# A change to a kernel

A Trainium2 kernel in raw Bass. Each change is traced through the code before it is run; then its result is given, and at the end why.

## The inputs

From the reference program:

~~~python
D_MODEL = 1024
BATCH = 1
SEQ = 512
DEPTH = 2
ATT_HEAD_DIM = 64
ATT_DIM = D_MODEL // 2
ATT_HEADS = ATT_DIM // ATT_HEAD_DIM
Q_BLOCK = 128
CONV_DIM = D_MODEL // 2
CONV_WIDTH = 3
POOL_WINDOWS = (2, 4, 8, 16)
N_POOL_GROUPS = len(POOL_WINDOWS)
POOL_DIM = D_MODEL // 2
POOL_GROUP_DIM = POOL_DIM // N_POOL_GROUPS
N_BRANCHES = 3
BRANCH_DIM = D_MODEL // 2
IN_COLS = 3 * ATT_DIM + 3 * CONV_DIM + POOL_DIM + N_BRANCHES * D_MODEL
PEER_HEADS = 8
N_KEYS = 128
N_EXPERTS = N_KEYS * N_KEYS
PEER_QUERY_DIM = 256
PEER_HALF_DIM = PEER_QUERY_DIM // 2
PEER_TOPK = 16
PEER_TOKEN_CHUNK = 128
PLE_DIM = 256
RMS_EPS = 1e-6
kernel_name = "hybrid_stickbreak_conv_pool_peer"
_drawn_inputs = setup_inputs
def setup_inputs(seed: int = 0) -> dict:
    key = jax.random.key(seed)
    ks = jax.random.split(key, 20)
    def nrm(k, shape, scale):
        return jax.random.normal(k, shape, jnp.float32) * scale
    return {
        "x": nrm(ks[0], (BATCH, SEQ, D_MODEL), 1.0),
        "p": nrm(ks[1], (DEPTH, BATCH, SEQ, PLE_DIM), 1.0),
        "norm_mix": 1.0 + nrm(ks[2], (DEPTH, D_MODEL), 0.02),
        "w_in": nrm(ks[3], (DEPTH, D_MODEL, IN_COLS), D_MODEL ** -0.5),
        "q_norm": 1.0 + nrm(ks[4], (DEPTH, ATT_HEAD_DIM), 0.02),
        "k_norm": 1.0 + nrm(ks[5], (DEPTH, ATT_HEAD_DIM), 0.02),
        "conv_w": nrm(ks[6], (DEPTH, CONV_WIDTH, CONV_DIM), CONV_WIDTH ** -0.5),
        "pool_w": nrm(ks[7], (DEPTH, N_POOL_GROUPS, POOL_GROUP_DIM, POOL_GROUP_DIM), POOL_GROUP_DIM ** -0.5),
        "pool_scale": 1.0 + nrm(ks[8], (DEPTH, POOL_DIM), 0.02),
        "w_branch": nrm(ks[9], (DEPTH, N_BRANCHES, BRANCH_DIM, D_MODEL), BRANCH_DIM ** -0.5),
        "w_out": nrm(ks[10], (DEPTH, D_MODEL, D_MODEL), D_MODEL ** -0.5),
        "norm_ffn": 1.0 + nrm(ks[11], (DEPTH, D_MODEL), 0.02),
        "w_query": nrm(ks[12], (DEPTH, D_MODEL, PEER_HEADS * PEER_QUERY_DIM), D_MODEL ** -0.5),
        "sub_keys": nrm(ks[13], (DEPTH, PEER_HEADS, 2, N_KEYS, PEER_HALF_DIM), PEER_HALF_DIM ** -0.5),
        "expert_u": nrm(ks[14], (DEPTH, N_EXPERTS, D_MODEL), D_MODEL ** -0.5),
        "expert_v": nrm(ks[15], (DEPTH, N_EXPERTS, D_MODEL), PEER_HEADS ** -0.5),
        "norm_ple": 1.0 + nrm(ks[16], (DEPTH, D_MODEL), 0.02),
        "w_ple_gate": nrm(ks[17], (DEPTH, D_MODEL, D_MODEL), D_MODEL ** -0.5),
        "w_ple_proj": nrm(ks[18], (DEPTH, PLE_DIM, D_MODEL), PLE_DIM ** -0.5),
    }
def setup_inputs(seed=0):
    import zlib
    import numpy as np
    out = dict(_drawn_inputs(seed))
    spreads = {}
    factors = {'q_norm': 4.365, 'k_norm': 4.07, 'pool_scale': 2.696, 'norm_ple': 32.829}
    for name, (base, spread) in spreads.items():
        noise = np.random.default_rng([zlib.crc32(name.encode()), seed]).standard_normal(out[name].shape)
        drawn = base * np.exp(spread * noise) if base else spread * noise
        out[name] = __import__('jax').numpy.asarray(drawn.astype(out[name].dtype))
    for name, factor in factors.items():
        out[name] = (out[name] * factor).astype(out[name].dtype)
    return out
~~~

## The kernel

This version passes the check below. Parts that the changes do not touch are left out, as marked.

~~~python
import concourse.bass as bass
from concourse import mybir
from contextlib import ExitStack, contextmanager
P = 128
D, SEQ, DEPTH = 1024, 512, 2
DC = D // P
DH, SCALE_ROOT = 64, 8.0
NBLK = SEQ // P
PAIRS = 4
GROUPS = 4
NB = 3
HP, NK, TOPK = 16, 128, 16
# ... lines 13 to 15 left out
RING, RAW, AHEAD = 8, 4, 4
# ... lines 17 to 25 left out
N_U = N_QRY + HP
N_V = N_U + NK
N_PT = N_V + NK
N_PLE = N_PT + 4
# ... lines 30 to 73 left out
class Steps:
    def __init__(self, eng, sem, passed):
        self.eng, self.sem, self.base, self.k, self.passed = eng, sem, 0, 0, passed
    def link(self, ins, apart=False):
        self.k += 1
        ins.then_inc(self.sem, 1)
        self.eng.wait_ge(self.sem, self.base + self.k)
        if apart:
            self.eng.sem_inc(self.passed, 1)
    @contextmanager
    def loop(self, trips, per, start=0):
# ... lines 85 to 90 left out
def trunk_kernel(nc, xT, stream, keys, vec, out):
    f32, f32r, u32 = mybir.dt.float32, mybir.dt.float32r, mybir.dt.uint32
# ... lines 93 to 101 left out
    def sb(name, off, shape, dt=f32):
        return nc.alloc_sbuf_tensor_at(name, shape, dt, offset=off)
    KB = 1024
    o_h, o_c, o_raw, o_ring, o_x = area(16 * KB), area(4 * KB), area(16 * KB), area(64 * KB), area(32 * KB)
    o_r, o_t, o_b = area(32 * KB), area(19 * KB), area(24 * KB)
# ... lines 107 to 113 left out
    tri_r = sb("tri_r", o_c + 1536, [P, P], f32r)
    ones_r = sb("ones_r", o_c + 2048, [P, P], f32r)
# ... lines 116 to 121 left out
    lo = [sb(f"lo{i}", o_ring + 8 * KB * i + 4 * KB, [P, 1024], f32r) for i in range(RING)]
    xh = sb("xh", o_x, [P, DC, SEQ], f32r)
    xl = sb("xl", o_x + 16 * KB, [P, DC, SEQ], f32r)
    brh = sb("brh", o_x, [P, 2, GROUPS, SEQ], f32r)
    brl = sb("brl", o_x + 16 * KB, [P, 2, GROUPS, SEQ], f32r)
    sq = sb("sq", o_t + 39 * KB, [P, 2, SEQ])
    sqs = sb("sqs", o_t + 36 * KB, [P, SEQ])
    rs = [sb("rs_mix", o_t + 16 * KB, [P, SEQ]), sb("rs_ffn", o_t + 36 * KB + 512, [P, SEQ]), sb("rs_ple", o_t + 8 * KB, [P, SEQ])]
    rs2 = sb("rs2", o_t + 12800, [P, SEQ])
    rsT = sb("rsT", o_c + 3776, [P, NBLK])
    xn = [sb(f"xn{c}", o, [P, SEQ]) for c, o in enumerate(
# ... lines 133 to 156 stand in the diff
    ml = sb("ml", o_r + 32 * KB, [P, DC, SEQ], f32r)
    keyhl = sb("keyhl", o_r, [P, HP, 2, NK], f32r)
    qh = sb("qh", o_r + 16 * KB, [P, 2, SEQ], f32r)
    ql = sb("ql", o_r + 20 * KB, [P, 2, SEQ], f32r)
    keyraw = sb("keyraw", o_r + 24 * KB, [P, HP, NK])
    SC = sb("SC", o_t, [P, NBLK, HP, NK])
    tabs = sb("tabs", o_t + 32 * KB, [P, 2, M])
    S2 = sb("S2", o_r, [P, HP, NK])
    eqj = sb("eqj", o_r, [P, PH, TOPK, TOPK])
    cand = sb("cand", o_r + 8 * KB, [P, PH, TOPK, TOPK])
    eqi = sb("eqi", o_r + 8 * KB, [P, PH, TOPK, TOPK])
    cand2 = sb("cand2", o_r, [P, PH, TOPK * TOPK])
    o_s = o_r + 16 * KB
    hv = sb("hv", o_s, [P, HP, TOPK])
    hx = sb("hx", o_s + KB, [P, HP, TOPK], u32)
    hxf = sb("hxf", o_s + 2 * KB, [P, HP, TOPK])
    tv = sb("tv", o_s + 3 * KB, [P, PH, TOPK])
    tx = sb("tx", o_s + 3 * KB + 512, [P, PH, TOPK], u32)
    txa = sb("txa", o_s + 4 * KB, [P, 2, PH, TOPK], u32)
    txf = sb("txf", o_s + 5 * KB, [P, 2, PH, TOPK])
    ex = sb("ex", o_s + 6 * KB, [P, PH, TOPK])
    ssum = sb("ssum", o_t + 38 * KB, [P, 2, PH])
    slot3 = sb("slot3", o_s + 6 * KB + 512, [P, 3, PH, TOPK])
    found = sb("found", o_r + 16 * KB, [P, 2, 2, 4, NK], f32r)
    LB = sb("LB", o_r + 24 * KB, [P, 2, 4, 2, NK], f32r)
    gates = sb("gates", o_t + 35 * KB, [P, 2, M], f32r)
    eo = sb("eo", o_t + 39 * KB, [P, 2, SEQ])
    stage = [sb("stage0", o_t, [P, NK, TB]), sb("stage1", o_r, [P, NK, TB])]
    cell = [sb(f"cell{i}", o_r + 512 * i, [P, PH, TOPK]) for i in range(4)]
    celli = [sb(f"celli{i}", o_r + 2 * KB + 512 * i, [P, PH, TOPK], u32) for i in range(2)]
    tail_h = sb("tail_h", o_t + 36 * KB + 512, [P, SLOTS], u32)
    tail_v = sb("tail_v", o_t + 37 * KB, [P, SLOTS], u32)
    tail_g = sb("tail_g", o_t + 37 * KB + 512, [P, SLOTS])
    ah = sb("ah", o_r, [P, 2, EG, M], f32r)
    al = sb("al", o_r + 12 * KB, [P, 2, EG, M], f32r)
    af = sb("af", o_r + 24 * KB, [P, EG, M])
    gb = sb("gb", o_t, [P, 2, NTB, EG * TB])
    eb = sb("eb", o_t + 12 * KB, [P, 2, EG, M])
# ... lines 195 to 198 left out
    vout = sb("vout", o_r, [P, MT, D])
    ge = sb("ge", o_t + 16 * KB, [P, 2, SEQ])
    pj = sb("pj", o_t + 20 * KB, [P, DC, SEQ])
    ctx = ExitStack()
    with ctx:
        banks = ctx.enter_context(nc.psum_tensor("banks", [P, 8, SEQ], f32))
# ... lines 205 to 210 stand in the diff
        raw_in = [sem(f"raw_in{i}") for i in range(RAW)]
        hi_split = sem("hi_split")
        lo_split = sem("lo_split")
        tile_done = sem("tile_done")
# ... lines 215 to 224 left out
        xn_ready, xh_ready, xl_ready, x_read = sem("xn_ready"), sem("xh_ready"), sem("xl_ready"), sem("x_read")
        rs_ready, rs_turned = sem("rs_ready"), sem("rs_turned")
        gate_scaled, ple_scaled, pj_out = sem("gate_scaled"), sem("ple_scaled"), sem("pj_out")
        ple_added = sem("ple_added")
# ... lines 229 to 237 stand in the diff
        sc_high = sem("sc_high")
        keys_hi, keys_lo, qh_ready, scores_out, sc_ready = sem("keys_hi"), sem("keys_lo"), sem("qh_ready"), sem("scores_out"), sem("sc_ready")
        top_ready, ex_ready, slots_ready, turned, tabs_ready = sem("top_ready"), sem("ex_ready"), sem("slots_ready"), sem("turned"), sem("tabs_ready")
        found_ready = sem("found_ready")
        hot_ready, hot_added, gates_low = sem("hot_ready"), sem("hot_added"), sem("gates_low")
        hot_used = sem("hot_used")
        staged = sem("staged")
        table_out = [sem("table_out0"), sem("table_out1")]
# ... lines 246 to 252 stand in the diff
        def late_bank(m):
            return bank[(1, 0, 7, 3)[m - EARLY_PJ]]
        def apart(eng):
            eng.sem_inc(passed, 1)
# ... lines 257 to 262 left out
        def _(sp):
            def load(n, at):
                for r in range(RAW):
                    sp.wait_ge(lo_split, n + (r + 1))
                    sp.dma_start(raw[r][:, :], stream[bass.ds(at + r, 1), :, :].rearrange("a p n -> (a p) n"))\
                      .then_inc(raw_in[r], 16)
            with sp.Fori(0, DEPTH) as l:
# ... lines 270 to 278 left out
                for z, at in enumerate((1, 3, 5, 6)):
# ... lines 280 to 288 left out
        def _(pool):
            steps = Steps(pool, pool_step, passed)
# ... lines 291 to 297 left out
            for r in (0, DH):
                steps.link(pool.memset(headones[r:r + DH, r:r + DH], 1.0))
# ... lines 300 to 303 left out
            def keep_later(buf, sb_, done):
                d = buf[sb_][:, 0:P]
                pool.affine_select(out=d, in_=d, compare_op=ALU.is_gt, fill=0.0,
                                   base=0, pattern=[[1, P]], channel_multiplier=-1).then_inc(done, 1)
            def gather_squares(o):
                pool.wait_ge(sq_ready, o * DC + 2)
                pool.tensor_tensor(sqs[:, :], sq[:, 0, :], sq[:, 1, :], ALU.add).then_inc(sq_used, 2)
                for c in range(2, DC - 1):
                    pool.wait_ge(sq_ready, o * DC + c + 1)
                    pool.wait_ge(sq_used, 2 + o * DC + c)
                    pool.tensor_tensor(sqs[:, :], sqs[:, :], sq[:, c % 2, :], ALU.add).then_inc(sq_used, 1)
# ... lines 315 to 330 stand in the diff
                    pool.wait_ge(hi_split, n + 1)
                    pool.tensor_tensor(lo[k % RING][:, :], raw[k % RAW][:, :], hi[k % RING][:, :].bitcast(f32),
                                       ALU.subtract).then_inc(lo_split, 1)
# ... lines 334 to 338 left out
                def cells(q):
                    apart(pool)
                    pool.indirect_dma_start(hval[:, q:q + 1], None, early_cells,
                                            bass.IndirectOffsetOnAxis(tail_h[:, q:q + 1], 0)).then_inc(h_in[q // 4 % 2], 16)
                def rows(j):
# ... lines 344 to 346 left out
                    pool.indirect_dma_start(vrow[j % 4][:, :], None, stream_rows,
                                            bass.IndirectOffsetOnAxis(tail_v[:, j:j + 1], 0)).then_inc(vrow_in[j % 4], 16)
                pool.wait_ge(tail_ready, l + 1)
                pool.wait_ge(tile_done, RING + l * T + N_V)
# ... lines 351 to 363 left out
        def _(act):
# ... lines 365 to 371 left out
            def split(l, k, i=0):
                n, turn = number(l, k, i)
                w = width(k)
                act.wait_ge(raw_in[k % RAW], turn * 16 + 16)
                act.wait_ge(tile_done, n + 1)
                act.activation(hi[k % RING][:, 0:w], raw[k % RAW][:, 0:w], ACT.Copy).then_inc(hi_split, 1)
# ... lines 378 to 386 left out
            def round_h(l, k, c):
                gain = vt[:, bass.ds(l * (3 * DC) + C_GAIN + k * DC + c, 1)]
                act.activation(xh[:, c, :], hT[:, c, :], ACT.Copy, scale=gain).then_inc(xh_ready, 1)
# ... lines 390 to 406 left out
            act.activation(tri_r[:, :], negtri[:, :], ACT.Copy).then_inc(signs_ready, 1)
            act.activation(ones_r[:, :], negones[:, :], ACT.Copy).then_inc(signs_ready, 1)
            with act.Fori(0, DEPTH) as l:
                root(l, 0)
                act.wait_ge(scale_ready, l + 1)
                act.activation(rs2[:, :], rs[0][:, :], ACT.Square).then_inc(square_ready, 1)
                with act.Fori(0, PAIRS) as b:
                    s2 = l * (2 * PAIRS) + b * 2
                    act.wait_ge(dve_evac, 4 + l * V_ALL + b * 8 + 1)
                    act.activation(ksq[:, :], qb[:, :], ACT.Square).then_inc(qk_sq, 1)
                    split(l, 4, b)
                    act.wait_ge(qk_ssq, s2 + 1)
                    act.activation(qrs[:, :], bank[2][:, :], ACT.Sqrt, bias=vt[:, C_QEPS:C_QEPS + 1])\
                       .then_inc(qk_root, 1)
                    act.wait_ge(dve_evac, 4 + l * V_ALL + b * 8 + 2)
                    act.activation(ksq[:, :], kb[:, :], ACT.Square).then_inc(qk_sq, 1)
                    split(l, 5, b)
                    act.wait_ge(qk_ssq, s2 + 2)
                    act.activation(ksq[:, :], bank[3][:, :], ACT.Sqrt, scale=1.0 / DH, bias=vt[:, C_EPS:C_EPS + 1])\
# ... lines 426 to 453 stand in the diff
                def squash(j, m):
                    act.wait_ge(gate_scaled, 2 + l * (NB * DC) + j * DC + m + 1)
                    g = G3[:, bass.ds(j, 1), m, :].rearrange("p a t -> p (a t)")
# ... lines 457 to 464 left out
                for c in range(GROUPS):
                    act.wait_ge(x_read, l * X_READ + (NB - 1) * (DC - 1) + c + 1)
                    act.activation(brh[:, 0, c, :], BR[:, 0, c, :], ACT.Copy).then_inc(br_hi, 1)
                squash(NB - 1, DC - 1)
                split(l, N_GATE + DC - 1 + AHEAD, NB - 1)
                for j in range(NB):
                    if j == 1:
                        act.wait_ge(tile_done, RING + l * T + N_BR)
                    if j == 2:
                        act.wait_ge(tile_done, RING + l * T + N_BR + DC // 2)
                    for c in range(GROUPS if j else 0):
                        act.activation(brh[:, j % 2, c, :], BR[:, j, c, :], ACT.Copy).then_inc(br_hi, 1)
# ... lines 477 to 479 left out
                for m in range(DC):
# ... lines 481 to 483 left out
                    act.activation(mh[:, m, :], G3[:, 0, m, :], ACT.Copy).then_inc(mix_hi, 1)
# ... lines 485 to 489 left out
                act.wait_ge(tile_done, RING + l * T + N_QRY)
# ... lines 491 to 493 left out
                act.activation(keyhl[:, :, 0, :], keyraw[:, :, :], ACT.Copy).then_inc(keys_hi, 1)
                def take_scores(l, k):
                    act.wait_ge(scores_out, l * HP + k + 1)
                    for z in range(2):
                        part = bank[score_bank(k) + z][:, :].rearrange("p (c h k) -> p c h k", h=2, k=NK)
                        out = act.activation(SC[:, z * 2:z * 2 + 2, k, :], part[:, :, 0, :], ACT.Copy)
                    out.then_inc(sc_high, 1)
                def round_xn(c):
# ... lines 502 to 504 left out
                    act.activation(xh[:, c, :], xn[c][:, :], ACT.Copy).then_inc(xh_ready, 1)
                for k in range(HP):
# ... lines 507 to 509 left out
                    act.wait_ge(tile_done, RING + l * T + N_QRY + k + 1)
                    act.activation(qh[:, k % 2, :], bank[k % 2][:, :], ACT.Copy).then_inc(qh_ready, 1)
# ... lines 512 to 522 left out
                def dense_gelu(k, row, i=0):
                    e = k - N_U
                    act.wait_ge(tile_done, RING + l * T + i * 8 + k + 1)
# ... lines 526 to 535 left out
                def exponents(c):
                    act.wait_ge(top_ready, l * NBLK + c + 1)
                    act.activation(ex[:, :, :], ex[:, :, :], ACT.Exp, scale=rsT[:, c:c + 1]).then_inc(ex_ready, 1)
# ... lines 539 to 654 left out
        def _(dve):
# ... lines 656 to 660 left out
            dve.sem_inc(pv_taken, 1)
# ... lines 662 to 665 left out
            def split(l, k, i=0):
                n, _ = number(l, k, i)
                w = width(k)
                dve.wait_ge(hi_split, n + 1)
                dve.tensor_tensor(lo[k % RING][:, 0:w], raw[k % RAW][:, 0:w],
                                  hi[k % RING][:, 0:w].bitcast(f32), ALU.subtract).then_inc(lo_split, 1)
            def inverse(l, k):
                dve.wait_ge(root_ready, l * 3 + k + 1)
                ins = dve.reciprocal(rs[k][:, :], rs[k][:, :])
                link(ins)
            def low_h(l, k, c, n):
                gain = vt[:, bass.ds(l * (3 * DC) + C_GAIN + k * DC + c, 1)]
                dve.wait_ge(xh_ready, n + c + 1)
                dve.scalar_tensor_tensor(xl[:, c, :], hT[:, c, :], gain, xh[:, c, :].bitcast(f32),
                                         ALU.mult, ALU.subtract).then_inc(xl_ready, 1)
# ... lines 681 to 690 left out
            with steps.loop(DEPTH, DVE_LAYER) as l:
# ... lines 692 to 695 left out
                with steps.loop(PAIRS, DVE_PAIR) as b:
                    n0 = l * T + b * 8 + RING
                    s1 = l * PAIRS + b
                    def taken(n):
                        dve.wait_ge(dve_evac, 4 + l * V_ALL + b * 8 + n)
                    dve.wait_ge(tile_done, n0 + 1)
                    dve.tensor_tensor(qb[:, :], bank[0][:, :], rs[0][:, :], ALU.mult).then_inc(dve_evac, 1)
                    split(l, 4, b)
                    dve.wait_ge(tile_done, n0 + 2)
                    dve.tensor_tensor(kb[:, :], bank[1][:, :], rs[0][:, :], ALU.mult).then_inc(dve_evac, 1)
                    dve.wait_ge(qk_root, s1 * 2 + 1)
                    link(dve.reciprocal(qrs[:, :], qrs[:, :]))
                    dve.scalar_tensor_tensor(qb[:, :], qb[:, :], vt[:, bass.ds(l + C_QG, 1)], qrs[:, :],
                                             ALU.mult, ALU.mult).then_inc(qk_ready, 1)
                    dve.wait_ge(tile_done, n0 + 3)
                    dve.tensor_tensor(vT[:, :], bank[4][:, :], rs[0][:, :], ALU.mult).then_inc(dve_evac, 1)
                    dve.wait_ge(qk_root, s1 * 2 + 2)
                    link(dve.reciprocal(ksq[:, :], ksq[:, :]))
# ... lines 714 to 739 stand in the diff
                            link(dve.tensor_tensor(pw[:, w + 1, 16:], pw[:, w, 16:], pw[:, w, 16 - (1 << w):16 + SEQ - (1 << w)],
                                                   ALU.add))
                        total = pw[:, bass.ds(b + 1, 1), :].rearrange("p a t -> p (a t)")
                        link(dve.scalar_tensor_tensor(pv[:, :], total[:, 16:], vt[:, bass.ds(b + C_WIN, 1)], pw[:, 0, 16:],
# ... lines 744 to 760 stand in the diff
                    dve.wait_ge(tile_done, n0 + 6)
                    dve.tensor_tensor(uc[:, 2:2 + SEQ], bank[0][:, :], ccb[:, :], ALU.mult).then_inc(dve_evac, 1)
                    taken(6)
                    y = BR[:, 1, bass.ds(b, 1), :].rearrange("p a t -> p (a t)")
# ... lines 765 to 781 stand in the diff
                    dve.wait_ge(tile_done, RING + l * T + N_GATE + j * 8 + m + 1)
                    dve.tensor_tensor(G3[:, bass.ds(j, 1), m, :].rearrange("p a t -> p (a t)"), bank[4 + m % 2][:, :],
                                      rs[0][:, :], ALU.mult).then_inc(gate_scaled, 1)
# ... lines 785 to 788 left out
                def branch_low(j):
                    for c in range(GROUPS):
                        dve.wait_ge(br_hi, (l * NB + j) * GROUPS + c + 1)
                        dve.tensor_tensor(brl[:, j % 2, c, :], BR[:, j, c, :], brh[:, j % 2, c, :].bitcast(f32), ALU.subtract)\
                           .then_inc(br_lo, 1)
                def mixed_low(m):
                    dve.wait_ge(mix_hi, l * DC + m + 1)
                    dve.tensor_tensor(ml[:, m, :], G3[:, 0, m, :], mh[:, m, :].bitcast(f32), ALU.subtract).then_inc(mix_lo, 1)
# ... lines 797 to 803 left out
                for j in range(NB):
                    for m in range(DC):
                        k = j * (DC // 2) + m // 2
                        if m % 2:
                            dve.wait_ge(tile_done, RING + l * T + N_BR + k + 1)
                        else:
                            dve.wait_ge(half_out, l * (NB * DC // 2) + k + 1)
                        dve.tensor_tensor(G3[:, j, m, :], G3[:, j, m, :], bank[m % 2][:, :], ALU.mult).then_inc(dve_evac, 1)
# ... lines 812 to 817 left out
                        if j:
                            dve.wait_ge(dve_evac, 4 + l * V_ALL + V_BR + j * DC + m + 1)
                            add = dve.tensor_tensor(G3[:, 0, m, :], G3[:, 0, m, :], G3[:, j, m, :], ALU.add)
                            if j == 1:
                                link(add)
                            else:
                                add.then_inc(mix_ready, 1)
# ... lines 825 to 827 left out
                for m in range(DC):
                    dve.wait_ge(tile_done, RING + l * T + N_OUT + m + 1)
                    dve.tensor_tensor(hT[:, m, :], hT[:, m, :], bank[m % 2][:, :], ALU.add).then_inc(dve_evac, 1)
# ... lines 831 to 835 left out
                dve.tensor_tensor(keyhl[:, :, 1, :], keyraw[:, :, :], keyhl[:, :, 0, :].bitcast(f32), ALU.subtract).then_inc(keys_lo, 1)
                def low_xn(c):
                    dve.wait_ge(xh_ready, l * (4 * DC) + 2 * DC + c + 1)
                    dve.tensor_tensor(xl[:, c, :], xn[c][:, :], xh[:, c, :].bitcast(f32), ALU.subtract).then_inc(xl_ready, 1)
                def take_scores(k):
                    dve.wait_ge(sc_high, l * HP + k + 1)
                    for z in range(2):
                        part = bank[score_bank(k) + z][:, :].rearrange("p (c h k) -> p c h k", h=2, k=NK)
                        out = dve.tensor_tensor(SC[:, z * 2:z * 2 + 2, k, :], SC[:, z * 2:z * 2 + 2, k, :], part[:, :, 1, :], ALU.add)
                    out.then_inc(sc_ready, 1)
                for k in range(HP):
# ... lines 847 to 859 left out
                    if 3 <= k < 3 + DC:
                        c = k - 3
                        dve.scalar_tensor_tensor(xn[c][:, :], hT[:, c, :], vt[:, bass.ds(l * (3 * DC) + C_GAIN + DC + c, 1)],
                                                 rs[1][:, :], ALU.mult, ALU.mult).then_inc(xn_ready, 1)
# ... lines 864 to 929 left out
                def one_hots(n):
                    u, cut = n % 2, slice(n * 4, n * 4 + 4)
                    dve.wait_ge(hot_used, l * QUADS + (n + 1))
                    two = [P, 2, 4, NK]
# ... lines 934 to 1028 left out
                def add_values(c):
                    dve.wait_ge(turned_back, l * DC + c + 1)
                    dve.tensor_tensor(hT[:, c, :], hT[:, c, :], bank[2 * c % 6 + c // 3 % 2][:, :], ALU.add).then_inc(dve_evac, 1)
# ... lines 1032 to 1055 left out
                for m in range(DC):
# ... lines 1057 to 1059 left out
                    dve.wait_ge(tile_done, RING + l * T + N_PLE + m + 1)
                    dve.tensor_tensor(ge[:, m % 2, :], bank[4 + m % 2][:, :], rs[2][:, :], ALU.mult).then_inc(ple_scaled, 1)
# ... lines 1062 to 1066 left out
                    dve.tensor_tensor(hT[:, m, :], hT[:, m, :], pj[:, m, :], ALU.add).then_inc(ple_added, 1)
# ... lines 1068 to 1074 left out
        def _(pe):
            pe.sem_inc(tile_done, RING)
# ... lines 1077 to 1079 left out
            def three(out_ap, w, mov_h, mov_l, first, last):
                slot, a = w
                for i, (st, mv) in enumerate(((hi, mov_h), (hi, mov_l), (lo, mov_h))):
                    ins = pe.matmul(out_ap, st[slot][:, a:a + P], mv, start=first and i == 0, stop=last and i == 2)
                return ins
            def dense(l, k, out_ap, mov, i=0, after=None, half=None, late=None, signal=False):
                if half != 1:
                    pe.wait_ge(lo_split, RAW + l * T + i * 8 + k + 1)
                for c in range(DC) if half is None else range(half * DC // 2, (half + 1) * DC // 2):
                    if late is not None and c == DC - 1:
                        last_sums(late)
                    if after is not None:
                        pe.wait_ge(after[0], after[1] + c + 1)
                    ins = three(out_ap, (k % RING, c * P), mov[0][:, c, :], mov[1][:, c, :], c == 0, c == DC - 1)
                    if signal and c < DC - 1:
                        ins.then_inc(x_read, 1)
                if half != 0:
                    ins.then_inc(tile_done, 1)
            def last_sums(o):
                pe.wait_ge(sq_used, 2 + o * DC + DC - 1)
                pe.matmul(bank[6][:, :], ones[:, :], sqs[:, :], start=True, stop=False, skip_group_check=True)
                pe.wait_ge(sq_ready, o * DC + DC)
                pe.matmul(bank[6][:, :], ones[:, :], sq[:, 1, :], start=False, stop=True,
                          skip_group_check=True).then_inc(sq_used, 1)
            with pe.Fori(0, DEPTH) as l:
                def pair(b, first):
                    s1 = l * PAIRS + b
                    v0 = l * V_ALL + b * 8
                    def taken(n):
                        pe.wait_ge(dve_evac, v0 + 4 + n)
                    def mix(k, to, half=None):
                        opening = first and k == 0
                        dense(l, k, bank[to][:, :], (xh, xl), b, (xl_ready, l * (4 * DC)) if opening else None, half,
                              late=l * 3 if opening else None)
# ... lines 1114 to 1152 stand in the diff
                    taken(1)
# ... lines 1154 to 1179 stand in the diff
                with pe.Fori(0, NB) as j:
                    for m in range(DC):
                        pe.wait_ge(gate_scaled, l * (NB * DC) + j * DC + m + 1)
                        dense(l, N_GATE + m, bank[4 + m % 2][:, :], (xh, xl), j, signal=m == DC - 1)
                for j in range(NB):
                    for m in range(DC):
# ... lines 1186 to 1189 left out
                        for c in range(GROUPS):
                            if m == 0:
                                pe.wait_ge(br_lo, (l * NB + j) * GROUPS + c + 1)
                            ins = three(bank[m % 2][:, :], (k % RING, (m % 2 * GROUPS + c) * P), brh[:, j % 2, c, :],
                                        brl[:, j % 2, c, :], c == 0, c == GROUPS - 1)
                        ins.then_inc(tile_done if m % 2 else half_out, 1)
# ... lines 1196 to 1198 left out
                def key_scores(k):
# ... lines 1200 to 1204 left out
                    for c in range(NBLK):
                        o = bank[score_bank(k) + c // 2][:, c % 2 * 2 * NK:(c % 2 + 1) * 2 * NK]
                        a, b_ = (t[:, k % 2, c * P:(c + 1) * P] for t in (qh, ql))
                        pe.matmul(o, a, keyhl[:, n, :, :].rearrange("p h k -> p (h k)"), start=True, stop=False,
                                  skip_group_check=True)
                        ins = pe.matmul(o[:, 0:NK], b_, keyhl[:, n, 0, :], start=False, stop=True, skip_group_check=True)
                    ins.then_inc(scores_out, 1)
                for k in range(HP):
# ... lines 1213 to 1217 left out
                    if k == 8:
                        pe.wait_ge(rs_ready, l + 1)
                        for c in range(NBLK):
                            ins = pe.transpose(bank[7][:, c * P:(c + 1) * P], rs[1][:, c * P:(c + 1) * P], ident[:, :])
                        ins.then_inc(rs_turned, 1)
# ... lines 1223 to 1227 left out
                def turn_slots(c):
                    pe.wait_ge(slots_ready, l * MT + c + 1)
                    for z in range(3):
                        ins = pe.transpose(bank[6][:, z * P:(z + 1) * P], slot3[:, z, :, :].rearrange("p h k -> p (h k)"),
                                           ident[:, :])
                    ins.then_inc(turned, 1)
# ... lines 1234 to 1240 left out
                for at, turns in HOT_PARTS:
                    with pe.Fori(0, turns) as i:
                        for k in range(8):
# ... lines 1244 to 1247 left out
                            for c in range(DC):
                                if c % 4 == 0 and c // 4 < len(quads):
# ... lines 1250 to 1252 left out
                                    for q in range(4):
                                        ins = pe.matmul(hot_bank[n % 2][q // 2][:, q % 2 * 2 * NK:(q % 2 + 1) * 2 * NK],
                                                        found[:, n % 2, 1, q, :], LB[:, n % 2, q, :, :].rearrange("p h k -> p (h k)"),
                                                        start=True, stop=True, skip_group_check=True)
                                    ins.then_inc(hot_used, 1)
                                ins = three(bank[4 + k % 2][:, :], ((N_U + e) % RING, c * P), xh[:, c, :], xl[:, c, :],
                                            c == 0, c == DC - 1)
                            ins.then_inc(tile_done, 1)
# ... lines 1261 to 1263 left out
                def values(i, z, first=False, last=False):
                    pe.wait_ge(al_ready, l * NG + i * 2 + z + 1)
                    for k in range(EG):
                        s = N_V + z * EG + k
                        pe.wait_ge(lo_split, RAW + l * T + i * 8 + s + 1)
                        for m in range(MT):
                            if first and k == 0 and m == MT - 1:
                                pe.wait_ge(act_evac, 2 + l * A_ALL + A_U + NK)
                            for n, (a, w) in enumerate(((ah, hi), (ah, lo), (al, hi))):
                                for h in range(2):
                                    ins = pe.matmul(bank[m * 2 + h][:, :], a[:, z, k, m * P:(m + 1) * P],
# ... lines 1275 to 1286 left out
                def project(m):
# ... lines 1288 to 1290 left out
                    for c in range(2):
                        pt, w = (N_PT + c) % RING, (N_PT + 2 + c) % RING
                        ins = three(to[:, :], (w, m * P), hi[pt][:, 0:SEQ], lo[pt][:, 0:SEQ], c == 0, c == 1)
# ... lines 1294 to 1297 left out
                def turn_values(c):
# ... lines 1299 to 1302 left out
                    for m in range(MT + 1):
                        rows = vout[:, m, c * P:(c + 1) * P] if m < MT else acc[:, c * P:(c + 1) * P]
                        ins = pe.transpose(bank[2 * c % 6 + c // 3 % 2][:, m * P:(m + 1) * P], rows, ident[:, :])
# ... lines 1306 to 1321 left out
                for c in range(DC):
# ... lines 1323 to 1326 left out
                    ins = three(bank[4][:, :], (N_PLE % RING, c * P), xh[:, c, :], xl[:, c, :], c == 0, c == DC - 1)
# ... lines 1328 to 1344 left out
def _stream(a, i):
# ... lines 1346 to 1350 left out
    mix = np.stack([q, k, v, pu, cc, cu, cb, pmap], axis=1).reshape(-1, P, 1024)
# ... lines 1352 to 1364 left out
def kernel(**inputs):
# ... lines 1366 to 1385 left out
    ins = {"xT": xT, "stream": stream, "keys": keys, "vec": vec}
# ... lines 1387 to 1393 left out
~~~

## The check

Each version is built for the chip and then run in the instruction-level simulator with its race detector on. The run must end, and the outputs must be finite and agree with the reference within bounds. A version can fail by a data race, a semaphore race, a deadlock, NaN or inf, wrong values, a read of memory that it has not written, or a refusal by the build. The simulator fills memory that was never written with NaN and refuses most reads of bytes that still belong to an earlier tile. The race detector takes semaphore waits and drains, with what follows from them, as order. Queue order serves between TensorE's matmuls and transposes, except in the row-tile case below; on another engine it does not order a compute instruction's write after an earlier compute instruction's read, whatever the distance. It also counts as data races, when nothing orders them, two engines on one PSUM bank and 32-partition quadrant, reads included; two matmuls from different row tiles of one tiling mode into one bank and quadrant; and two Pool instructions in which different Q7 cores both read or both write the same 16 partitions, the cores being counted from each operand's start partition. A wait on an engine's compute instruction covers its earlier compute instructions. Most reads of SBUF or PSUM bytes last written under another tensor's name are refused, padding included.

## Change 1, to the kernel above

~~~diff
--- before.py
+++ after.py
@@ -133,24 +133,23 @@
         [o_r + 24 * KB + 2 * KB * c for c in range(4)] + [o_t + 32 * KB, o_t + 34 * KB, o_t + 39 * KB, o_t + 41 * KB])]
     def packed(name, off, dt=f32):
         return [sb(f"{name}{s}", off + 4 * sum(SEQ - z * P for z in range(s)), [P, SEQ - s * P], dt) for s in range(NBLK)]
-    attE, attS, attW = packed("attE", o_r), packed("attS", o_r + 5 * KB), packed("attW", o_r)
-    attSl, attSh = packed("attSl", o_r + 5 * KB, f32r), packed("attSh", o_r + 10 * KB, f32r)
-    first_w = [sb(f"first_w{s}", o, [P, SEQ - s * P]) for s, o in enumerate(
-        (o_r + 21 * KB, o_t + 29 * KB // 2, o_r + 23 * KB, o_t + 18 * KB))]
-    heads_w = [first_w, attW]
+    attS = [packed(f"attS{h}_", o_r + 5 * KB * h) for h in range(2)]
+    attSl = [packed(f"attSl{h}_", o_r + 5 * KB * h, f32r) for h in range(2)]
+    attW = [packed(f"attW{h}_", o_r + 5 * KB * h) for h in range(2)]
+    attSh = [packed(f"attSh{h}_", o_r + (10 + 5 * h) * KB, f32r) for h in range(2)]
+    vT = sb("vT", o_r + 10 * KB, [P, SEQ])
+    qrs = sb("qrs", o_r + 20 * KB, [P, SEQ])
+    ksq = sb("ksq", o_r + 22 * KB, [P, SEQ])
     qb = sb("qb", o_r + 24 * KB, [P, SEQ])
     kb = sb("kb", o_r + 26 * KB, [P, SEQ])
     vb = sb("vb", o_r + 28 * KB, [P, NBLK, P])
-    vT = sb("vT", o_r + 30 * KB, [P, SEQ])
-    qrs = sb("qrs", o_r + 15 * KB, [P, SEQ])
-    ksq = sb("ksq", o_r + 17 * KB, [P, SEQ])
-    ccb = sb("ccb", o_r + 19 * KB, [P, SEQ])
+    ccb = sb("ccb", o_r + 30 * KB, [P, SEQ])
     uc = sb("uc", o_t, [P, 2 + SEQ])
     pw = sb("pw", o_t + 2112, [P, 5, 16 + SEQ])
     pfirst = sb("pfirst", o_t + 2112 + 10560, [P, 16])
-    pv = sb("pv", o_r + 15 * KB, [P, SEQ])
-    ph = sb("ph", o_r + 30 * KB, [P, SEQ], f32r)
-    pl = sb("pl", o_r + 17 * KB, [P, SEQ], f32r)
+    pv = sb("pv", o_r + 20 * KB, [P, SEQ])
+    ph = sb("ph", o_r + 24 * KB, [P, SEQ], f32r)
+    pl = sb("pl", o_r + 22 * KB, [P, SEQ], f32r)
     BR = sb("BR", o_b, [P, NB, GROUPS, SEQ])
     G3 = sb("G3", o_r, [P, NB, DC, SEQ])
     mh = sb("mh", o_r + 16 * KB, [P, DC, SEQ], f32r)
@@ -205,6 +204,8 @@
         bank = [banks[:, i, :] for i in range(8)]
         hot_pair = [banks[:, b:b + 2, :].rearrange("p z (t h k) -> p h k (z t)", h=2, k=NK) for b in (6, 0)]
         hot_bank = [bank[6:8], bank[0:2]]
+        att = [[bank[4], bank[6][:, 0:3 * P], bank[3][:, 0:2 * P], bank[6][:, 3 * P:SEQ]],
+               [bank[5], bank[7][:, 0:3 * P], bank[3][:, 2 * P:SEQ], bank[7][:, 3 * P:SEQ]]]
         def sem(name):
             return ctx.enter_context(nc.semaphore(name))
         x_in, vec_in, keys_in, out_done = [sem(f"x_in{z}") for z in range(4)], sem("vec_in"), sem("keys_in"), sem("out_done")
@@ -229,9 +230,11 @@
         scale_ready, square_ready = sem("scale_ready"), sem("square_ready")
         qk_sq, qk_ssq, qk_root, qk_ready = sem("qk_sq"), sem("qk_ssq"), sem("qk_root"), sem("qk_ready")
         v_turned, v_ready = sem("v_turned"), sem("v_ready")
-        z_ready, abs_ready, ln_ready, sp_ready = sem("z_ready"), sem("abs_ready"), sem("ln_ready"), sem("sp_ready")
-        sp_masked, arg_ready, w_ready, w_masked = sem("sp_masked"), sem("arg_ready"), sem("w_ready"), sem("w_masked")
-        sp_hi, sp_lo, signs_ready = sem("sp_hi"), sem("sp_lo"), sem("signs_ready")
+        def two(name):
+            return [sem(f"{name}{h}") for h in range(2)]
+        z_ready, abs_ready, ln_ready, sp_ready = two("z_ready"), two("abs_ready"), two("ln_ready"), two("sp_ready")
+        sp_masked, arg_ready, w_ready, w_masked = two("sp_masked"), two("arg_ready"), two("w_ready"), two("w_masked")
+        sp_hi, sp_lo, signs_ready = two("sp_hi"), two("sp_lo"), sem("signs_ready")
         pv_ready, pv_taken = sem("pv_ready"), sem("pv_taken")
         pooled, pooled_hi, pooled_lo = sem("pooled"), sem("pooled_hi"), sem("pooled_lo")
         br_hi, br_lo, mix_ready, mix_hi, mix_lo = sem("br_hi"), sem("br_lo"), sem("mix_ready"), sem("mix_hi"), sem("mix_lo")
@@ -246,7 +249,7 @@
         gate_in = [sem("gate_in0"), sem("gate_in1")]
         early_in, early_out = [sem("early_in0"), sem("early_in1")], [sem("early_out0"), sem("early_out1")]
         a_ready, ah_ready, al_ready = sem("a_ready"), sem("ah_ready"), sem("al_ready")
-        exp_ready, dve_step, pool_step = sem("exp_ready"), sem("dve_step"), sem("pool_step")
+        exp_ready, dve_step, pool_step = two("exp_ready"), sem("dve_step"), sem("pool_step")
         block = ctx.enter_context(nc.Block())
         def score_bank(k):
             return 6 if k == HP - 2 else 4 - k % 2 * 2
@@ -315,16 +318,17 @@
             gather_squares(0)
             with pool.Fori(0, DEPTH) as l:
                 with pool.Fori(0, PAIRS) as b:
-                    for z in range(2):
-                        a = l * (8 * PAIRS) + b * 8 + z * 4
+                    a = l * (4 * PAIRS) + b * 4
+                    for h in range(2):
                         for i, s in enumerate(reversed(range(NBLK))):
-                            pool.wait_ge(sp_ready, a + i + 1)
+                            pool.wait_ge(sp_ready[h], a + i + 1)
                             apart(pool)
-                            keep_later(attS, s, sp_masked)
+                            keep_later(attS[h], s, sp_masked[h])
+                    for h in range(2):
                         for i, s in enumerate(reversed(range(NBLK))):
-                            pool.wait_ge(w_ready, a + i + 1)
+                            pool.wait_ge(w_ready[h], a + i + 1)
                             apart(pool)
-                            keep_later(heads_w[z], s, w_masked)
+                            keep_later(attW[h], s, w_masked[h])
                 gather_squares(l * 3 + 1)
                 def split(k, i=0):
                     n = l * T + i * 8 + k
@@ -426,28 +430,39 @@
                        .then_inc(qk_root, 1)
                     act.preload_act_table_set("natural_log_exp_and_others")
                     split(l, 6, b)
-                    for h in range(2):
-                        a = (s2 + h) * 4
+                    a = l * (4 * PAIRS) + b * 4
+                    def decay(h):
                         for i, s in enumerate(reversed(range(NBLK))):
-                            act.wait_ge(abs_ready, a + i + 1)
-                            act.activation(attE[s][:, :], attE[s][:, :], ACT.Exp, scale=-1.0)\
-                               .then_inc(exp_ready, 1)
+                            act.wait_ge(abs_ready[h], a + i + 1)
+                            act.activation(attS[h][s][:, :], attS[h][s][:, :], ACT.Exp, scale=-1.0)\
+                               .then_inc(exp_ready[h], 1)
+                    def logs(h):
                         for i, s in enumerate(reversed(range(NBLK))):
-                            act.wait_ge(exp_ready, a + i + 1)
-                            act.activation(attE[s][:, :], attE[s][:, :], ACT.Ln, bias=1.0)\
-                               .then_inc(ln_ready, 1)
+                            act.wait_ge(exp_ready[h], a + i + 1)
+                            act.activation(attS[h][s][:, :], attS[h][s][:, :], ACT.Ln, bias=1.0)\
+                               .then_inc(ln_ready[h], 1)
+                    def high_sums(h):
                         for i, s in enumerate(reversed(range(NBLK))):
-                            act.wait_ge(sp_masked, a + i + 1)
-                            act.activation(attSh[s][:, :], attS[s][:, :], ACT.Copy).then_inc(sp_hi, 1)
-                        split(l, 7 if h == 0 else 9, b)
-                        if h:
-                            act.wait_ge(pooled, l * PAIRS + b + 1)
-                            act.activation(ph[:, :], pv[:, :], ACT.Copy).then_inc(pooled_hi, 1)
-                        for i, s in enumerate(reversed(range(NBLK))):
-                            act.wait_ge(arg_ready, a + i + 1)
-                            act.activation(heads_w[h][s][:, :], bank[4 + s][:, s * P:SEQ], ACT.Exp)\
-                               .then_inc(w_ready, 1)
-                        split(l, 8 if h == 0 else 10, b)
+                            act.wait_ge(sp_masked[h], a + i + 1)
+                            act.activation(attSh[h][s][:, :], attS[h][s][:, :], ACT.Copy).then_inc(sp_hi[h], 1)
+                    def weights(h):
+                        act.wait_ge(arg_ready[h], l * PAIRS + b + 1)
+                        for s in reversed(range(NBLK)):
+                            act.activation(attW[h][s][:, :], att[h][s], ACT.Exp).then_inc(w_ready[h], 1)
+                    decay(0)
+                    logs(0)
+                    decay(1)
+                    high_sums(0)
+                    logs(1)
+                    high_sums(1)
+                    split(l, 7, b)
+                    weights(0)
+                    split(l, 8, b)
+                    weights(1)
+                    act.wait_ge(pooled, l * PAIRS + b + 1)
+                    act.activation(ph[:, :], pv[:, :], ACT.Copy).then_inc(pooled_hi, 1)
+                    split(l, 9, b)
+                    split(l, 10, b)
                     split(l, 11, b)
                 act.wait_ge(dve_evac, 4 + l * V_ALL + V_BR)
                 apart(act)
@@ -714,26 +729,23 @@
                     dve.scalar_tensor_tensor(kb[:, :], kb[:, :], vt[:, bass.ds(l + C_KG, 1)], ksq[:, :],
                                              ALU.mult, ALU.mult).then_inc(qk_ready, 1)
                     split(l, 5, b)
-                    def softplus(h, meanwhile):
-                        a = s1 * 8 + h * 4
+                    a = s1 * 4
+                    def magnitudes(h):
+                        seen = (1, 2, 3, 4) if h == 0 else (1, 3, 3, 4)
+                        for n, s in zip(seen, reversed(range(NBLK))):
+                            dve.wait_ge(z_ready[h], a + n)
+                            dve.tensor_scalar(attS[h][s][:, :].bitcast(u32), att[h][s].bitcast(u32),
+                                              0x7FFFFFFF, None, ALU.bitwise_and).then_inc(abs_ready[h], 1)
+                    def softplus(h):
                         for i, s in enumerate(reversed(range(NBLK))):
-                            dve.wait_ge(z_ready, a + i + 1)
-                            dve.tensor_scalar(attE[s][:, :].bitcast(u32), bank[4 + s][:, s * P:SEQ].bitcast(u32),
-                                              0x7FFFFFFF, None, ALU.bitwise_and).then_inc(abs_ready, 1)
-                        if meanwhile is not None:
-                            meanwhile()
+                            dve.wait_ge(ln_ready[h], a + i + 1)
+                            dve.scalar_tensor_tensor(attS[h][s][:, :], att[h][s], 0.0,
+                                                     attS[h][s][:, :], ALU.max, ALU.add).then_inc(sp_ready[h], 1)
+                    def low_sums(h):
                         for i, s in enumerate(reversed(range(NBLK))):
-                            dve.wait_ge(ln_ready, a + i + 1)
-                            dve.scalar_tensor_tensor(attS[s][:, :], bank[4 + s][:, s * P:SEQ], 0.0,
-                                                     attE[s][:, :], ALU.max, ALU.add).then_inc(sp_ready, 1)
-                        for i, s in enumerate(reversed(range(NBLK))):
-                            dve.wait_ge(sp_hi, a + i + 1)
-                            dve.tensor_tensor(attSl[s][:, :], attS[s][:, :],
-                                              attSh[s][:, :].bitcast(f32), ALU.subtract).then_inc(sp_lo, 1)
-                    def turn_v():
-                        dve.wait_ge(v_turned, s1 + 1)
-                        dve.tensor_copy(vb[:, :, :].rearrange("p s c -> p (s c)"), bank[2][:, :]).then_inc(v_ready, 1)
-                        split(l, 6, b)
+                            dve.wait_ge(sp_hi[h], a + i + 1)
+                            dve.tensor_tensor(attSl[h][s][:, :], attS[h][s][:, :],
+                                              attSh[h][s][:, :].bitcast(f32), ALU.subtract).then_inc(sp_lo[h], 1)
                     def pool_tokens():
                         taken(4)
                         for w in range(GROUPS):
@@ -744,17 +756,23 @@
                                                       ALU.mult, ALU.subtract))
                         link(dve.tensor_tensor(pfirst[:, :], total[:, 16:32], vt[:, bass.ds(b * 16 + C_CNT, 16)], ALU.mult))
                         dve.tensor_tensor(pv[:, 0:16], pfirst[:, :], pw[:, 0, 16:32], ALU.subtract).then_inc(pooled, 1)
-                    softplus(0, turn_v)
+                    magnitudes(0)
+                    magnitudes(1)
                     dve.wait_ge(tile_done, n0 + 4)
                     dve.tensor_tensor(pw[:, 0, 16:], bank[0][:, :], rs[0][:, :], ALU.mult).then_inc(dve_evac, 1)
-                    split(l, 7, b)
+                    softplus(0)
+                    low_sums(0)
+                    split(l, 6, b)
+                    softplus(1)
+                    dve.wait_ge(v_turned, s1 + 1)
+                    dve.tensor_copy(vb[:, :, :].rearrange("p s c -> p (s c)"), bank[2][:, :]).then_inc(v_ready, 1)
                     dve.wait_ge(tile_done, n0 + 5)
                     dve.wait_ge(square_ready, l + 1)
                     dve.tensor_tensor(ccb[:, :], bank[1][:, :], rs2[:, :], ALU.mult).then_inc(dve_evac, 1)
+                    low_sums(1)
+                    split(l, 7, b)
                     pool_tokens()
                     split(l, 8, b)
-                    softplus(1, None)
-                    split(l, 9, b)
                     dve.wait_ge(pooled_hi, s1 + 1)
                     dve.tensor_tensor(pl[:, :], pv[:, :], ph[:, :].bitcast(f32), ALU.subtract).then_inc(pooled_lo, 1)
                     taken(5)
@@ -765,17 +783,18 @@
                     def tap(j):
                         return vt[:, bass.ds(l * (GROUPS * 3) + b * 3 + (C_CW + j), 1)]
                     link(dve.tensor_scalar(y, uc[:, 0:SEQ], tap(0), None, ALU.mult))
+                    split(l, 9, b)
                     for j in range(1, 3):
                         link(dve.scalar_tensor_tensor(y, uc[:, j:j + SEQ], tap(j), y, ALU.mult, ALU.add))
+                    link(dve.tensor_tensor(y, y, rs[0][:, :], ALU.mult))
+                    dve.wait_ge(pv_ready, s1 + 1)
+                    dve.tensor_copy(BR[:, 0, bass.ds(b, 1), :].rearrange("p a t -> p (a t)"), bank[2][:, :])\
+                       .then_inc(pv_taken, 1)
                     split(l, 10, b)
                     dve.wait_ge(tile_done, n0 + 7)
-                    link(dve.tensor_tensor(y, y, rs[0][:, :], ALU.mult))
                     dve.tensor_tensor(y, bank[1][:, :], y, ALU.mult).then_inc(dve_evac, 1)
-                    dve.wait_ge(pv_ready, s1 + 1)
-                    dve.tensor_copy(BR[:, 0, bass.ds(b, 1), :].rearrange("p a t -> p (a t)"), bank[3][:, :])\
-                       .then_inc(pv_taken, 1)
                     dve.wait_ge(tile_done, n0 + 8)
-                    dve.tensor_scalar(BR[:, 2, bass.ds(b, 1), :].rearrange("p a t -> p (a t)"), bank[2][:, :],
+                    dve.tensor_scalar(BR[:, 2, bass.ds(b, 1), :].rearrange("p a t -> p (a t)"), bank[3][:, :],
                                       vt[:, bass.ds(l * GROUPS + b + C_PS, 1)], None, ALU.mult).then_inc(dve_evac, 1)
                     split(l, 11, b)
                 def scale_gate(j, m):
@@ -1114,39 +1133,38 @@
                     def ssq(z):
                         pe.wait_ge(qk_sq, s1 * 2 + z + 1)
                         pe.matmul(bank[2 + z][:, :], headones[:, :], ksq[:, :], start=True, stop=True).then_inc(qk_ssq, 1)
-                    def scores(h):
+                    def score(h, s, opens):
                         r = h * DH
-                        for s in reversed(range(NBLK)):
-                            pe.matmul(bank[4 + s][:, s * P:SEQ], kb[r:r + DH, s * P:(s + 1) * P], qb[r:r + DH, s * P:SEQ],
-                                      start=True, stop=True, skip_group_check=True).then_inc(z_ready, 1)
+                        pe.matmul(att[h][s], kb[r:r + DH, s * P:(s + 1) * P], qb[r:r + DH, s * P:SEQ],
+                                  start=opens, stop=True, skip_group_check=True).then_inc(z_ready[h], 1)
                     def remain(h):
-                        a = s1 * 8 + h * 4
                         for i, s in enumerate(reversed(range(NBLK))):
-                            pe.wait_ge(sp_lo, a + i + 1)
+                            pe.wait_ge(sp_lo[h], s1 * 4 + i + 1)
                             for j in range(s, NBLK):
                                 for part in (attSh, attSl):
-                                    ins = pe.matmul(bank[4 + s][:, j * P:SEQ], (tri_r if j == s else ones_r)[:, :],
-                                                    part[j][:, :], start=False, stop=True, skip_group_check=True)
-                            ins.then_inc(arg_ready, 1)
+                                    ins = pe.matmul(att[h][s][:, (j - s) * P:], (tri_r if j == s else ones_r)[:, :],
+                                                    part[h][j][:, :], start=False, stop=True, skip_group_check=True)
+                        ins.then_inc(arg_ready[h], 1)
                     def weigh_both():
-                        pe.wait_ge(w_masked, s1 * 8 + 8)
+                        for h in range(2):
+                            pe.wait_ge(w_masked[h], s1 * 4 + 4)
                         for s in range(NBLK):
                             for h in range(2):
                                 r = h * DH
-                                ins = pe.matmul(bank[3][r:r + DH, s * P:SEQ], vb[:, s, r:r + DH], heads_w[h][s][:, :],
+                                ins = pe.matmul(bank[2][r:r + DH, s * P:SEQ], vb[:, s, r:r + DH], attW[h][s][:, :],
                                                 start=s == 0, stop=s == NBLK - 1, skip_group_check=True)
                         return ins
                     taken(-1)
                     mix(0, 0)
                     taken(0)
                     mix(1, 1)
+                    pe.wait_ge(pv_taken, s1 + 1)
                     if not first:
                         ssq(0)
                     mix(2, 4, 0)
                     if first:
                         ssq(0)
                         mix(2, 4, 1)
-                    pe.wait_ge(pv_taken, s1 + 1)
                     ssq(1)
                     if not first:
                         mix(2, 4, 1)
@@ -1154,26 +1172,30 @@
                     mix(3, 0)
                     taken(3)
                     pe.wait_ge(qk_ready, s1 * 2 + 2)
-                    scores(0)
+                    score(0, 3, True)
+                    score(1, 3, True)
+                    score(0, 2, True)
+                    score(1, 1, False)
                     for s in range(NBLK):
                         ins = pe.transpose(bank[2][:, s * P:(s + 1) * P], vT[:, s * P:(s + 1) * P], ident[:, :])
                     ins.then_inc(v_turned, 1)
+                    score(0, 1, False)
+                    score(1, 2, False)
+                    score(0, 0, True)
+                    score(1, 0, True)
                     mix(4, 1)
                     remain(0)
                     taken(4)
-                    mix(5, 0, 0)
-                    pe.wait_ge(w_ready, s1 * 8 + 4)
-                    scores(1)
-                    mix(5, 0, 1)
+                    mix(5, 0)
+                    remain(1)
                     taken(5)
                     mix(6, 1, 0)
-                    remain(1)
+                    pe.wait_ge(v_ready, s1 + 1)
+                    weigh_both().then_inc(pv_ready, 1)
                     mix(6, 1, 1)
                     pe.wait_ge(pooled_lo, s1 + 1)
                     pe.wait_ge(lo_split, RAW + l * T + b * 8 + 8)
-                    three(bank[2][:, :], (7, 0), ph[:, :], pl[:, :], True, True).then_inc(tile_done, 1)
-                    pe.wait_ge(v_ready, s1 + 1)
-                    weigh_both().then_inc(pv_ready, 1)
+                    three(bank[3][:, :], (7, 0), ph[:, :], pl[:, :], True, True).then_inc(tile_done, 1)
                 pair(0, True)
                 with pe.Fori(1, PAIRS) as b:
                     pair(b, False)
~~~

### Trace

1. Hunks in order.
- SBUF: `attS`, `attSl`, `attW` per head at `o_r` + 0 and 5 KiB; `attSh` at 10 and 15; `vT` 10; `qrs`/`pv` 20; `ksq`/`pl` 22; `ph` 24 (over `qb`); `ccb` 30.
- `att`: head 0 uses bank 4 (s=0), bank 6 columns 0:384 (s=1), bank 3 0:256 (s=2), bank 6 384:512 (s=3); head 1 uses bank 5, bank 7 0:384, bank 3 256:512, bank 7 384:512.
- Eleven attention semaphores, `exp_ready` among them, become per-head pairs (two hunks).
- Pool: masks per head, base `l*16 + b*4`.
- ACT: `decay`, `logs`, `high_sums`, `weights`; `arg_ready[h]` counts once per pair.
- DVE: `magnitudes` with `seen`, `softplus`, `low_sums`; reordered; attention output from bank 2, pool map from bank 3.
- PE: eight interleaved `score` calls, `remain`, `weigh_both` into bank 2, `pv_taken` wait earlier, `three` into bank 3.

2. SBUF layout. A packed set is 4·(512+384+256+128) = 5120 bytes, so the four regions tile 0 to 20 KiB; `ccb` ends at 32 KiB, the end of `o_r`. Nothing grows. Can `attSh[0]` overwrite `vT` before the transposes read it? `high_sums(0)` waits on `sp_masked[0]`, which follows `softplus(0)`, which follows `dve.wait_ge(z_ready[1], a + 4)`; that is `score(1, 0, True)`, issued after the transposes, and a wait covers the engine's earlier instructions. Closed. `ph` over `qb` is written after `weights(1)`, whose `arg_ready[1]` wait covers every score. `attW[h]` over `attSl[h]` is written behind `arg_ready[h]`, the last reader. The names also chain: `attS` is written by `magnitudes`, `attSl` by `low_sums`, `attW` by `weights`, each before its first read.

3. Accumulation bits. The Trainium skill's "PSUM — Partial Sum Buffer" states that a starting matmul clears the bits of the whole bank on the quadrants it writes, and that a later one without the flag overwrites where they are clear. Bank 6: `score(0, 3, True)` clears and sets 384:512; `score(0, 1, False)` overwrites 0:384. Bank 7 runs the same way with `score(1, 3, True)` and `score(1, 1, False)`. Bank 3: `score(0, 2, True)`, then `score(1, 2, False)` on 256:512. All bits are then set, so `remain` adds. The slices agree: s=1, j=2 gives `att[h][1][:, 128:]`, 256 columns, and `part[h][2]` has 256. `weigh_both` starts each head on its own quadrants of bank 2.

4. Bank hand-over before the scores. Bank 2: `pv_taken` starts at 1, and `pe.wait_ge(pv_taken, s1 + 1)` now precedes `ssq(0)`; b=0 waits for 1, b=1 for 2 (the copy of pair 0), l=1, b=3 for 8. Bank 3: `taken(0)` is the eighth `dve_evac` of the previous pair, the new read of bank 3, ahead of `ssq(1)`. The Sqrt reads of banks 2 and 3 lie behind `qk_ready` at `s1*2 + 2`; bank 4 lies behind `taken(3)`; banks 5 to 7 lie behind the previous pair's `w_masked` waits, in a layer's first pair behind `taken(3)`. Every bank is free when the scores begin.

5. `magnitudes(0)` against the scores, l=0, b=0, a=0. `z_ready[0]` rises in the order s=3 (1), s=2 (2), s=1 (3), s=0 (4). With `seen = (1, 2, 3, 4)` the first DVE instruction waits for `z_ready[0] >= 1` and reads `att[0][3]`, bank 6 columns 384:512, all 128 partitions. PE writes bank 6 again in `score(0, 1, False)`, columns 0:384, also 128 partitions. Is the read ordered with that write? The DVE wait names only the first matmul, and it does not cover later ones. On PE, the lines from `score(0, 3, True)` to `score(1, 0, True)` contain no wait, and PE never waits on `abs_ready`. The same skill page warns that two engines on one bank and quadrant collide even at disjoint columns, and the check counts exactly that. The DVE read of bank 6 and the PE write of bank 6 are unordered: a bank conflict, present in the program order itself. For b=1 (waits 5 to 8) and the last pair (a=28) the pattern repeats.

6. The second instruction has the same shape: `z_ready[0] >= 2`, a read of bank 3 0:256, while `score(1, 2, False)` writes bank 3 256:512 later with nothing between them. The s=1 read (value 3) follows both bank 6 writes, and s=0 has bank 4 alone.

7. `magnitudes(1)`. `z_ready[1]` rises s=3, s=1, s=2, s=0, so `seen = (1, 3, 3, 4)` gives each block its own data. The s=3 read of bank 7 at value 1 looks exposed to `score(1, 1, False)`, but DVE has already passed `z_ready[0] >= a + 4`, from `score(0, 0, True)`, which covers that earlier write. Head 1 is ordered here.

8. Row tiles. `score(0, 2, True)` uses rows 0:64 and `score(1, 2, False)` rows 64:128, both into bank 3 on all quadrants. Only the transposes and two other scores stand between them, with no wait or drain. Whether full-array transposes separate them, the Trainium skill does not say; this is a possible second fault of the same class.

9. Later sharing of bank 3. `remain(0)` writes bank 3 0:256 once `sp_lo[0] >= a + 2`; `softplus(1)` reads bank 3 256:512 after `low_sums(0)` with no wait on that write. `weights(0)` reads bank 3 after `arg_ready[0]`, while `remain(1)` writes it behind `sp_lo[1]` only, which ACT's earlier `high_sums(1)` releases. Both pairs are further conflicts.

10. Progress. `mix(4, 1)` and `mix(5, 0)` need splits 4 and 5, issued before the attention steps. `remain(0)` needs `low_sums(0)`, fed by `high_sums(0)`; ACT's `decay(1)` ahead of it needs only `magnitudes(1)`. Pool's four `sp_ready[0]` waits precede those of head 1, as DVE produces them. `mix(6, 1, 0)` needs split 6 and `taken(5)`, both ahead of `low_sums(1)`. DVE's split 8 needs ACT's, behind `weights(0)`, which `remain(0)` releases. `pooled` precedes `pooled_hi`; `pv_ready` is now raised before tile `n0 + 7`, the order DVE waits in. No cycle appears. The definition of `number` is left out.

11. Counts and operands. Each per-head semaphore gains 4 per pair, `arg_ready[h]` gains 1, and `dve_evac` keeps 8. The number of `link` calls is unchanged, so `DVE_PAIR` holds. Each DVE instruction takes one PSUM input, Pool touches only SBUF, and each matmul output stays inside one bank. Eleven semaphores are added; the total cannot be formed from the printed lines.

12. Weighing. The printed lines give no refusal by the build, no deadlock and no wrong arithmetic. The conflict of step 5 is certain on every schedule and is met in the first pair of the first layer: `magnitudes(0)` reads bank 6 at `z_ready[0] >= 1` while `score(0, 1, False)` is still free to write it. Step 6 follows directly, then step 9; step 8 is possible and of the same class. The forecast is a data race on PSUM.

Verdict before the run: it fails with a data race (chance of passing: 4 in 100).

### Result

The version failed with a data race.

~~~text
PsumBankConflict: PSUM bank conflict (core 0): PE WRITE(banks) and the earlier PE WRITE(banks) both use PSUM bank 3, partitions 0-31, and nothing orders them: the earlier instruction is PE instruction #103 and engine PE is only synchronized with PE instructions through #76. PSUM collision: two Tensor Engine matmuls from different row tiles (stationary operands at SBUF partitions 0 and 64, tiling mode 64x128) write the same PSUM bank quadrant (partitions 0-127 and 0-127) without ordering. The PE array runs different row tiles of one tiling mode concurrently; on trn2 this is NRT error 1004 (PSUM_COLLISION) at 4 or more fp32 columns per matmul and silently wrong sums at 1-2 columns.
Prior Instruction I-10288 :  PE Matmult out=[dt.float32@banks_set+1536:[[4096, 128], [1, 256]]] in=[dt.float32@qb_135_set+256:[[512, 64], [1, 256]], dt.float32@kb_136_set+256:[[512, 64], [1, 128]]] start_tensor_calc=True stop_tensor_calc=True tile_size=(64, 128) tile_position=(0, 0)  update:S[z_ready0]++1
Current Instruction I-10295 :  PE Matmult out=[dt.float32@banks_set+1792:[[4096, 128], [1, 256]]] in=[dt.float32@qb_135_set+33024:[[512, 64], [1, 256]], dt.float32@kb_136_set+33024:[[512, 64], [1, 128]]] start_tensor_calc=False stop_tensor_calc=True tile_size=(64, 128) tile_position=(64, 0)  update:S[z_ready1]++1
~~~

## Trying a fix

Step 8 found it: prior I-10288 is `score(0, 2, True)` at row 0, current I-10295 `score(1, 2, False)` at row 64, both in bank 3. PE must wait for completion between them; steps 5, 6 and 9 need PSUM waits too.

~~~diff
--- before.py
+++ after.py
@@ -732,5 +732,5 @@
                     a = s1 * 4
                     def magnitudes(h):
-                        seen = (1, 2, 3, 4) if h == 0 else (1, 3, 3, 4)
+                        seen = (3, 4, 4, 4) if h == 0 else (1, 3, 3, 4)
                         for n, s in zip(seen, reversed(range(NBLK))):
                             dve.wait_ge(z_ready[h], a + n)
@@ -1141,4 +1141,6 @@
                         for i, s in enumerate(reversed(range(NBLK))):
                             pe.wait_ge(sp_lo[h], s1 * 4 + i + 1)
+                            if s == 2:
+                                pe.wait_ge((sp_ready[1], w_ready[0])[h], s1 * 4 + 2)
                             for j in range(s, NBLK):
                                 for part in (attSh, attSl):
@@ -1181,4 +1183,5 @@
                     ins.then_inc(v_turned, 1)
                     score(0, 1, False)
+                    pe.wait_ge(z_ready[0], s1 * 4 + 3)
                     score(1, 2, False)
                     score(0, 0, True)
~~~

`z_ready[0]` at 3 covers `score(0, 2, True)`; `seen` now covers every score in banks 6 and 3. In `remain`, block 2 waits for `softplus(1)`'s, then `weights(0)`'s, reads of bank 3. No count changes. The new waits close no cycle: `softplus(1)` needs no `remain`, and `weights(0)` needs only `remain(0)`. An SBUF fault resting on left-out lines is the main remaining risk. Chance of passing: 85 in 100.

The patched version passed the check.

The run confirms that the three added waits of a pair (one on `z_ready[0]`, one in each `remain`) and the three raised counts in `seen` together satisfy the check; none was run alone, nor was the patched version run on a chip. The patch cures the fault: a completion wait now separates the two row tiles. Given up is overlap between heads: block 2 of `remain(0)` waits for `softplus(1)`'s read, and of `remain(1)` for `weights(0)`'s. Those two waits exist because `att` still shares bank 3.

## Why change 1 failed

The deciding rule comes from the message and agrees with the Trainium skill's "PSUM — Partial Sum Buffer": matmuls from different row tiles of one tiling mode may not use one bank and quadrant unordered. Disjoint columns do not help. The original kernel also reused `bank[4 + s]` for both heads, but `pe.wait_ge(w_ready, s1 * 8 + 4)` stood before `scores(1)`.

That page reports error 1004 where such writes overlap; whether these two overlap on a chip, with six instructions between, was not run.

The trace in hindsight. The outcome was reached by a cause other than the reported one. Step 5 decided it with the VectorE read of bank 6, which the printed lines leave unordered, but which no run reported. Step 8 named the reported pair exactly. Its "a possible second fault" is too weak: the check refuses queue order across row tiles of one tiling mode in one bank and quadrant, so the fault was certain. Step 12 is too weak in the same way and ranks it last: "Step 6 follows directly, then step 9; step 8 is possible"; it was reported first. The result settles step 8's doubt for the detector: the four transposes give no order. The patched version orders the accesses of steps 5, 6 and 9 by waits, so its pass does not show which of them the check would have reported. Step 10 rested on the left-out `number`; the pass bears out that no deadlock lay there.

To carry over. When a change repacks PSUM banks among matmuls whose operands start at different partitions, list each bank's writers by row tile. Any bank and quadrant written from two row tiles of one tiling mode needs the earlier write ordered before the later one by a semaphore wait, a drain or what follows from these, or separate banks, even at disjoint columns.
